# A change to a kernel

A Trainium2 kernel in raw Bass. Each change is traced through the code before it is run; then its result is given, and at the end why.

## The inputs

From the reference program:

~~~python
D_MODEL = 1024
BATCH = 1
SEQ = 512
DEPTH = 2
GRID_W = 64
CTX_LEN = 256
HEAD_DIM = 64
D_MIX = D_MODEL
A_HEADS = D_MIX // (2 * HEAD_DIM)
A_DIM = A_HEADS * HEAD_DIM
B_Q_HEADS = D_MIX // (2 * HEAD_DIM)
B_KV_HEADS = max(1, B_Q_HEADS // 4)
B_Q_DIM = B_Q_HEADS * HEAD_DIM
B_KV_DIM = B_KV_HEADS * HEAD_DIM
C_HEADS = D_MIX // HEAD_DIM
C_DIM = C_HEADS * HEAD_DIM
EVEN_SPLITS = (3 * A_DIM, A_DIM, A_HEADS, A_HEADS, A_HEADS, A_HEADS, B_Q_DIM, B_KV_DIM, B_KV_DIM)
IN_EVEN = sum(EVEN_SPLITS)
IN_ODD = 3 * C_DIM
SHORT_CONV = 3
DELTA_CHUNK = 64
Q_BLOCK = 128
NA_ROWS_MAX = 8
NA_COLS = 16
ROPE_THETA = 10000.0
N_EXPERTS = 16
EXPERT_FF = D_MODEL
EC_CAPACITY = 2
N_EVEN = (DEPTH + 1) // 2
N_ODD = DEPTH // 2
EPS = 1e-6
F32 = jnp.float32
kernel_name = 'hybrid_deltanet_gqa_natten_ecmoe_dit'
~~~

The reference program's inputs, by name, type and shape:

~~~text
x: float32 [1, 512, 1024]
c: float32 [1, 1024]
ctx: float32 [1, 256, 1024]
c_ctx: float32 [1024]
ada_w: float32 [2, 1024, 6144]
ada_b: float32 [2, 6144]
ln1_g: float32 [2, 1024]
ln2_g: float32 [2, 1024]
even_w_in: float32 [1, 1024, 2848]
even_conv_w: float32 [1, 3, 1536]
even_a_log: float32 [1, 2, 8]
even_dt_bias: float32 [1, 2, 8]
even_out_norm_g: float32 [1, 64]
even_q_norm_g: float32 [1, 64]
even_k_norm_g: float32 [1, 64]
even_w_out: float32 [1, 1024, 1024]
odd_w_in: float32 [1, 1024, 3072]
odd_rpb: float32 [1, 16, 15, 31]
odd_w_out: float32 [1, 1024, 1024]
router_w: float32 [2, 1024, 16]
expert_w_gate: float32 [2, 16, 1024, 1024]
expert_w_up: float32 [2, 16, 1024, 1024]
expert_w_down: float32 [2, 16, 1024, 1024]
final_norm_g: float32 [1024]
~~~

## The kernel

This version passes the check below. Parts that the changes do not touch are left out, as marked.

~~~python
from contextlib import ExitStack
import numpy as np
import concourse.bass as bass
from concourse import mybir
from concourse.alu_op_type import AluOpType as ALU
ACT = mybir.ActivationFunctionType
AX = mybir.AxisListType.X
F32 = mybir.dt.float32
P = 128
D = 1024
KT = D // P
CTX, LAT = 256, 512
TOK = CTX + LAT
CT, LT = CTX // P, LAT // P
NT = CT + LT
HD = 64
AH = 8
OH = 16
NE = 16
CAP_L, CAP_C = 2 * LAT // NE, 2 * CTX // NE
EPS = 1e-6
RING = 8
PADL = 64
AW = CTX + 2 * PADL + LAT
LO = CTX + PADL
# ... lines 26 to 44 left out
    sel = np.zeros((P, 8, P), np.float32)
# ... lines 46 to 103 left out
def bc(ap, shape):
    return ap.broadcast_to(shape)
def build(nc, t, out):
    ctx = ExitStack()
    with ctx:
# ... lines 109 to 112 left out
        ps = ctx.enter_context(nc.psum_tensor("ps", [P, 8, 512], F32))
        hs = sb("h", NT * D)
        H = hs[:, :].rearrange("p (t d) -> p t d", t=NT)
        ring_t = sb("ring", RING * D)
        ring = ring_t[:, :].rearrange("p (u n) -> p u n", u=RING)
        base_t = sb("base", 321)
        IDENT, ONES, SLOT, PIDX = base_t[:, 0:P], base_t[:, P:2 * P], base_t[:, 256:320], base_t[:, 320:321]
        gate_t = sb("gates", 4 * D)
        GATE = gate_t[:, :].rearrange("p (w v n) -> p w v n", w=2, v=2)
        modT_t = sb("modT", 2 * 6 * KT)
        modT = modT_t[:, :].rearrange("p (v i k) -> p v i k", v=2, i=6)
# ... lines 124 to 128 left out
        AT = scale_t[:, :].rearrange("p (w v k) -> p w v k", w=2, v=2)
        stat_t = sb("stats", 32)
        eps_t = sb("eps", 2)
        EPSC, ONE = eps_t[:, 0:1], eps_t[:, 1:2]
        WORK = 52900 - NT * D - RING * D - 321 - 4 * D - 96 - 256 - 32 - 32 - 32 - 2 - 1536
        rows_sb = sb("modrows", 3 * 512)
        work = sb("work", WORK)
        def region(first, words, pattern=None, **kw):
            assert first + words <= WORK, (first, words, WORK)
            ap = work[:, first:first + words]
# ... lines 139 to 146 stand in the diff
        stream = []
        def add(kind, *args):
            stream.append((kind, args))
            return len(stream) - 1
        def landed(pe, u):
            pe.wait_ge(w_land[u % RING], 16 * (u // RING + 1))
            return ring[:, u % RING, :]
# ... lines 154 to 159 left out
        ada1_in = sem("ada1_in")
# ... lines 161 to 167 left out
        ROWS = rows_t[:, :].rearrange("p (r n) -> p r n", r=3)
        SEL = region(25000, 8 * P, "p (s m) -> p s m", s=8)
# ... lines 170 to 186 left out
        def ada_finish_pe(pe, l):
            pe.wait_ge(rows_ok, 3 * LB(l) + 2)
            for r in range(2):
                for m in range(4):
                    tr = pe.transpose(ps[:, 3 + r, m * P:(m + 1) * P], ROWS[:, r, m * P:(m + 1) * P], IDENT)
# ... lines 192 to 213 left out
        def ada_finish_dve(dve, l, step):
            dve.wait_ge(modT_mm, 1 * LB(l) + 1)
            for r in range(2):
                for m in range(4):
                    for a in range(2):
                        src = ps[:, 3 + r, m * P:(m + 1) * P].rearrange("p (g b v) -> p g b v", g=2, b=2)
# ... lines 220 to 230 left out
        NORMS = ["n1_0", "n2_0", "n1_1", "n2_1"]
# ... lines 232 to 294 left out
        A = region(0, KT * AW, "p (k t) -> p k t", k=KT)
        XN = region(7168, NT * D, "p (t d) -> p t d", t=NT)
        JUNK = region(13312, 2 * D, "p (b d) -> p b d", b=2)
        QKB = region(7168, NT * 640, "p (t n) -> p t n", t=NT)
        VB = region(11008, NT * P, "p (t n) -> p t n", t=NT)
# ... lines 300 to 313 left out
        PT = region(24648, 2 * TOK, "p (b n) -> p b n", b=2)
# ... lines 315 to 349 left out
        gq_s, gq_max, gq_exp, gq_tr, gq_pta, gq_ptd, gq_pv, gq_o, gq_rinv = (sem(n) for n in (
            "gq_s", "gq_max", "gq_exp", "gq_tr", "gq_pta", "gq_ptd", "gq_pv", "gq_o", "gq_rinv"))
# ... lines 352 to 485 left out
        def btrans_pe(pe):
            for tt in range(NT):
# ... lines 488 to 494 left out
                for c in range(5):
                    tr = pe.transpose(ps[:, b + c // 4, c % 4 * P:(c % 4 + 1) * P], QKB[:, tt, c * P:(c + 1) * P], IDENT)
# ... lines 497 to 503 left out
        def btrans_act(act):
            act.wait_ge(qtp_zero, 1)
            for tt in range(NT):
# ... lines 507 to 509 left out
                nc.scalar.copy(KTB[:, tt * P:(tt + 1) * P], ps[:, 2 * (tt % 2) + 1, 0:P]).then_inc(bqt_act, 1)
        ITEMS = 8 * NT
        def keys(n):
            return CTX if n // 8 < CT else TOK
        def gqa_pe(pe):
            pe.wait_ge(bqt_dve, NT)
            pe.wait_ge(bqt_act, NT)
            def scores(n):
                if n >= 2:
                    pe.wait_ge(gq_exp, n - 1)
                b, q = 2 * (n % 2), QTP[:, n % 8, n // 8 * P:(n // 8 + 1) * P]
                mm = pe.matmul(ps[:, b, 0:min(512, keys(n))], q, KTB[:, 0:min(512, keys(n))], start=True, stop=True)
# ... lines 522 to 527 stand in the diff
                    scores(n + 1)
                pe.wait_ge(gq_exp, n + 1)
                if n >= 1:
                    pe.wait_ge(gq_pta, n)
                    pe.wait_ge(gq_ptd, n)
                nk = keys(n) // P
                for c in range(nk):
                    bank, col = (4 + c // 4, c % 4 * P) if nk > 2 else (4 + c, 0)
                    tr = pe.transpose(ps[:, bank, col:col + P], PB[:, n % 2, c * P:(c + 1) * P], IDENT)
                tr.then_inc(gq_tr, 1)
                if n % 16 == 0 and n >= 16:
                    pe.wait_ge(rows_ok, 3 + n // 16)
                if n == 0:
# ... lines 541 to 555 stand in the diff
                if n >= 2:
                    dve.wait_ge(gq_pv, n - 1)
                m = 512 if keys(n) > CTX else P
                nc.vector.tensor_copy(PT[:, n % 2, 0:m], ps[:, 4, 0:m]).then_inc(gq_ptd, 1)
            def tile_out(tt):
                dve.wait_ge(gq_exp, 8 * tt + 8)
                nc.vector.reciprocal(RINV[:, 8 * tt:8 * tt + 8], RSUM[:, 8 * tt:8 * tt + 8]).then_inc(gq_rinv, 1)
                dve.wait_ge(gq_rinv, tt + 1)
                dve.wait_ge(gq_pv, 8 * tt + 8)
                nc.vector.tensor_tensor(
                    YC[:, tt, 512:1024].rearrange("p (e s d) -> p s e d", e=2, d=HD),
                    ps[:, 6, :].rearrange("p (s e d) -> p s e d", e=2, d=HD),
                    bc(RINV[:, 8 * tt:8 * tt + 8].rearrange("p (s e) -> p s e", e=2).unsqueeze(3), [P, 4, 2, HD]),
                    ALU.mult).then_inc(gq_o, 1)
            for n in range(ITEMS + 1):
                if n < ITEMS:
# ... lines 572 to 574 left out
                    nc.vector.tensor_reduce(NEGM[:, n % 2:n % 2 + 1],
                                            ps[:, 2 * (n % 2):2 * (n % 2) + 2, :].rearrange("p b n -> p (b n)")[:, 0:keys(n)],
# ... lines 577 to 586 stand in the diff
                    act.wait_ge(gq_max, n + 1)
                    if n >= 2:
                        act.wait_ge(gq_tr, n - 1)
                    nc.scalar.activation(PB[:, n % 2, 0:keys(n)],
                                         ps[:, 2 * (n % 2):2 * (n % 2) + 2, :].rearrange("p b n -> p (b n)")[:, 0:keys(n)],
                                         ACT.Exp, bias=NEGM[:, n % 2:n % 2 + 1],
                                         accum_out=RSUM[:, n:n + 1]).then_inc(gq_exp, 1)
                if n >= 1:
                    m = n - 1
                    act.wait_ge(gq_tr, m + 1)
                    if m >= 2:
                        act.wait_ge(gq_pv, m - 1)
                    if keys(m) > CTX:
                        nc.scalar.copy(PT[:, m % 2, 512:768], ps[:, 5, 0:256]).then_inc(gq_pta, 1)
                    else:
                        nc.scalar.copy(PT[:, m % 2, P:2 * P], ps[:, 5, 0:P]).then_inc(gq_pta, 1)
        XS = region(16200, 2 * XW, "p (b n) -> p b n", b=2)
        CV = region(16200 + 2 * XW, 2 * XW, "p (b n) -> p b n", b=2)
        CC = region(7168, 3 * TOK, "p (b n) -> p b n", b=3)
        QKVT = region(20900, NT * 3 * 512, "p (t n) -> p t n", t=NT)
        cv_zero, cv_x, cv_c, cv_s, cv_tr, cv_outd, cv_outa, cv_xc = (sem(n) for n in (
            "cv_zero", "cv_x", "cv_c", "cv_s", "cv_tr", "cv_outd", "cv_outa", "cv_step"))
        def conv_pe(pe):
            def back(c):
# ... lines 611 to 615 left out
                for tt in range(NT):
                    bank, col = (b, (tt - CT) * P) if tt >= CT else (b + 1, tt * P)
                    tr = pe.transpose(ps[:, bank, col:col + P], CC[:, c % 3, tt * P:(tt + 1) * P], IDENT)
# ... lines 619 to 685 left out
        VLO = region(7168, 1024, "p (m n) -> p m n", m=32)
        NB = region(8192, 1024, "p (c r) -> p c r", c=32)
        T64 = region(8192, 1024, "p (t h n) -> p t h n", t=2, h=8)
        WB = region(9216, 1024, "p (i c) -> p i c", i=32)
        VUP = region(10240, 1024, "p (m n) -> p m n", m=32)
# ... lines 691 to 694 left out
        S = region(30504, 1024, "p (d q n) -> p d q n", d=2, q=4)
        DO = heads(31528, HD)
        ATB = region(0, 2048, "p (b h n) -> p b h n", b=2, h=8)
        RR, VN = heads(2048, HD), heads(2560, HD)
# ... lines 699 to 1131 left out
        og_sq, og_ss, og_rt, og_ok, yt_tr, yt_ok, yt_oka, h_back, op_mm, op_ok, op_x = (sem(n) for n in (
            "og_sq", "og_ss", "og_rt", "og_ok", "yt_tr", "yt_ok", "yt_oka", "h_back", "op_mm", "op_ok", "op_x"))
# ... lines 1134 to 1159 left out
        def yt_pe(pe):
            pe.wait_ge(og_ok, NT)
            for k in range(KT):
# ... lines 1163 to 1165 left out
                for tt in range(NT):
                    bank, col = (2 * (k % 2) + 1, tt * P) if tt < CT else (2 * (k % 2), (tt - CT) * P)
                    tr = pe.transpose(ps[:, bank, col:col + P], YC[:, tt, k * P:(k + 1) * P], IDENT)
# ... lines 1169 to 1178 left out
        def outproj_pe(pe, u0, tiles, ycols, mm_sem, ok_sem, base=0):
            for j in range(2 * len(tiles)):
                tt, half = tiles[j // 2], j % 2
# ... lines 1182 to 1192 left out
        def outproj_dve(dve, u0, tiles, mm_sem, prod_sem, ok_sem, w, PROD, base=0):
            n = 2 * len(tiles)
            for j in range(n + 1):
                if j < n:
                    tt, half = tiles[j // 2], j % 2
                    if j < n - 1:
                        dve.wait_ge(mm_sem, max(base - 1, 0) + j + 1)
                    else:
                        dve.wait_ge(w_free, u0 + KT)
                    v = 1 if tt < CT else 0
                    nc.vector.tensor_tensor(PROD[:, j % 4, :], ps[:, 4 + j % 4, :], GATE[:, w, v, half * 512:half * 512 + 512],
                                            ALU.mult).then_inc(ok_sem, 1)
                if j >= 1:
                    tt, half = tiles[(j - 1) // 2], (j - 1) % 2
                    dve.wait_ge(ok_sem, base + j)
                    hh = H[:, tt, half * 512:half * 512 + 512]
                    nc.vector.tensor_tensor(hh, hh, PROD[:, (j - 1) % 4, :], ALU.add).then_inc(prod_sem, 1)
        XM = region(0, NT * D, "p (t d) -> p t d", t=NT)
# ... lines 1211 to 1238 stand in the diff
            return range(NT) if l == 0 else range(CT, NT)
        def pick_pe(pe, l):
            n = NORMS[2 * l + 1]
            pe.wait_ge(mo["wr"], 16 * (l + 1))
# ... lines 1243 to 1250 left out
            mm.then_inc(mo["lg"], 1)
            pe.wait_ge(mo["aff"], l + 1)
            for tt in tiles_of(l):
                if tt < CT:
                    tr = pe.transpose(ps[0:C0 + NE, 6, tt * P:(tt + 1) * P], AFFC[:, tt, :], IDENT)
                else:
                    tr = pe.transpose(ps[0:NE, 5, (tt - CT) * P:(tt - CT + 1) * P], AFF[:, tt, :], IDENT)
            tr.then_inc(mo["aft"], 1)
            pe.wait_ge(mo["sid"], 2 * l + 2)
            n = C0 + NE if l == 0 else NE
            pe.transpose(ps[:, 4, 0:n], PICKF[0:n, :], IDENT[0:n, 0:n])
            pe.transpose(ps[:, 5, 0:n], TOPS[0:n, :], IDENT[0:n, 0:n]).then_inc(mo["sidt"], 1)
        def pick_act(act, l):
            t0 = tiles_of(l)[0]
            act.wait_ge(mo["sm_sub"], l + 1)
# ... lines 1266 to 1274 stand in the diff
            last.then_inc(mo["ste"], 1)
        def pick_dve(dve, l, step):
            t0, n = tiles_of(l)[0], len(tiles_of(l))
            rows = C0 + NE if l == 0 else NE
            dve.wait_ge(mo["lg"], l + 1)
# ... lines 1280 to 1294 left out
            nc.vector.tensor_tensor(AFF[:, CT:, :], LG[:, CT:, :], bc(MX[:, 2, CT:NT].unsqueeze(2), [P, LT, NE]),
                                    ALU.mult).then_inc(mo["aff"], 1)
            dve.wait_ge(mo["aft"], l + 1)
            if l == 0:
                nc.vector.tensor_copy(ROWS0[C0:C0 + NE, 0:CTX], ps[C0:C0 + NE, 6, 0:CTX])
            step(nc.vector.tensor_copy(ROWS0[0:NE, :], ps[0:NE, 5, 0:LAT]))
            for r in range(CAP_L // 8):
                some = slice(0, rows if r < CAP_C // 8 else NE)
                row, top, pick = ROWS0[some, :], TOPS[some, 8 * r:8 * r + 8], PICKU[some, 8 * r:8 * r + 8]
                step(nc.vector.max(top, row))
                last = nc.vector.max_index(pick, top, row)
                if r + 1 < CAP_L // 8:
# ... lines 1307 to 1496 stand in the diff
                    for k in range(KT):
                        for e in range(2):
                            j = u0 + 16 * m + 2 * k + e
                            sp.wait_ge(w_free, j - RING + 1 + p * 48)
                            src = t[name][l].rearrange("(q e) r n -> q e r n", e=2)
                            src = src[bass.ds(p, 1), e, k * P:(k + 1) * P, :].rearrange("q r n -> (q r) n")
                            sp.dma_start(ring[:, j % RING, :], src).then_inc(w_land[j % RING], 16)
        U_MOE = [len(stream), 0]
# ... lines 1505 to 1508 left out
        for kind in ("oq", "ok", "wv", "wout1"):
            for c in range(KT):
                add(kind, c)
        U_MOE[1] = len(stream) + OFF
        AO = region(0, KT * AW, "p (k t) -> p k t", k=KT)
        QO = region(7168, OH * LAT, "p (h t) -> p h t", h=OH)
# ... lines 1515 to 1519 left out
        OP = region(4096, 2 * 512, "p (b n) -> p b n", b=2)
        OPT = region(5120, 2 * 512, "p (b n) -> p b n", b=2)
        OPROD = region(0, 4 * 512, "p (b n) -> p b n", b=4)
        OB = region(29696, 2 * 512, "p (b n) -> p b n", b=2)
# ... lines 1524 to 1526 left out
        YO = QO
# ... lines 1528 to 1615 left out
            def values(n):
                j, h, g = n // OH, n % OH, n // 8
                pe.wait_ge(gq_pta, GB0 + n + 1)
                if n % 8 == 0 and g >= 2:
                    pe.wait_ge(gq_o, GO0 + g - 1)
                for c in range(4):
                    m = c if c < 2 else CT + j + c - 2
                    mm = pe.matmul(ps[:, 5 + g % 2, n % 8 * HD:(n % 8 + 1) * HD], OPT[:, n % 2, c * P:(c + 1) * P],
                                   VO[:, m, h * HD:(h + 1) * HD], start=(c == 0), stop=(c == 3))
                mm.then_inc(gq_pv, 1)
# ... lines 1626 to 1643 left out
        def oatt_dve(dve, step):
# ... lines 1645 to 1654 left out
            def turned(g):
                dve.wait_ge(o_yt, g + 1)
                j, half = g // 2, g % 2
                nc.vector.tensor_copy(YO[:, 4 * half:4 * half + 4, j * P:(j + 1) * P],
                                      ps[:, 7, :].rearrange("p (k n) -> p k n", k=4)).then_inc(o_yc, 1)
# ... lines 1660 to 1676 left out
        def rows_dve(dve):
            dve.wait_ge(o_yc, OITEMS // 8)
            for i in range(LT):
                src = YO[:, 0:KT, :].rearrange("p k (c r) -> p k r c", r=8)[:, :, 2 * i:2 * i + 2, :]
# ... lines 1681 to 1708 left out
        def odd_dve(dve, step):
# ... lines 1710 to 1717 left out
            outproj_dve(dve, U_OUT1, list(range(CT, NT)), op_mm, op_x, op_ok, 0, OPROD, OP0)
            dve.wait_ge(op_x, OP0 + 2 * LT)
        def odd_act(act):
            ada_finish_act(act, 1)
            norm_act(act, "n1_1", range(NT), OJUNK, True, 0, AO,
                     lambda act, i: act.wait_ge(mp["back"], 32))
# ... lines 1724 to 1731 stand in the diff
                if q >= 4:
                    pool.wait_ge(gq_max, GB0 + 4 * (q - 4) + 4)
                j = q // 4
                kind = (0, 1, 1, 2)[j]
                pool.dma_start(BIAS[:, q % 4], t["bias"][kind, :, 4 * (q % 4):4 * (q % 4) + 4, :]).then_inc(o_bias[q % 4], 16)
        FIN = region(0, LT * D, "p (t d) -> p t d", t=LT)
        def final_act(act):
            act.wait_ge(mp["back"], 48)
            for i in range(LT):
                if i >= 2:
                    act.wait_ge(sq_ok, 3 * NT + LT + i - 1)
# ... lines 1743 to 1755 left out
        def stream_units(sp, lo, hi, off):
            for u in range(lo, hi):
                kind, args = stream[u]
# ... lines 1759 to 1809 left out
        def _(pe):
# ... lines 1811 to 1827 left out
            pe.wait_ge(gq_exp, ITEMS)
            pe.wait_ge(gq_o, NT)
# ... lines 1830 to 1833 left out
            pe.wait_ge(yt_ok, KT)
            pe.wait_ge(yt_oka, KT)
# ... lines 1836 to 1846 stand in the diff
            nc.vector.memset(EPSC, EPS)
            nc.vector.memset(ONE, 1.0).then_inc(dve_eps, 1)
            nc.vector.memset(A[:, :, CTX:LO], 0.0)
            nc.vector.memset(A[:, :, LO + LAT:AW], 0.0)
# ... lines 1851 to 1864 left out
            dve.wait_ge(h_back, 32)
            outproj_dve(dve, U_OUT0, list(range(NT)), op_mm, op_x, op_ok, 0, PROD)
# ... lines 1867 to 1877 stand in the diff
            act.wait_ge(small_in, 32)
            act.wait_ge(sT_zero, 1)
            nc.scalar.activation(sT[:, :, 0:2], cT.rearrange("p (k v) -> p k v", v=2), ACT.Silu).then_inc(s_silu, 1)
# ... lines 1881 to 1893 left out
            gated_act(act)
            yt_act(act)
# ... lines 1896 to 1907 stand in the diff
            nc.gpsimd.memset(sT_t[:, :], 0.0).then_inc(sT_zero, 1)
            pool.wait_ge(am_ok, KT)
# ... lines 1910 to 1913 left out
            pool.dma_start(rows_t[:, :], t["adab"][1]).then_inc(ada1_in, 16)
# ... lines 1915 to 1918 left out
            pool.dma_start(H[:, 0:CT, :], t["ctx"].rearrange("(t p) d -> p t d", p=P)).then_inc(h_back, 16)
            pool.dma_start(H[:, CT:NT, :], t["x"].rearrange("(t p) d -> p t d", p=P)).then_inc(h_back, 16)
# ... lines 1921 to 1932 stand in the diff
    arrays = lay_out({name: np.asarray(value) for name, value in inputs.items()})
    nc = _bacc.Bacc("TRN2", target_bir_lowering=False, num_devices=1)
    t = {name: nc.dram_tensor(name, list(value.shape), F32, kind="ExternalInput").ap() for name, value in arrays.items()}
    out = nc.dram_tensor("out", [LAT, D], F32, kind="ExternalOutput").ap()
    build(nc, t, out)
    result = _run(nc, [arrays], core_ids=[0])
    return result.results[0]["out"].reshape(1, LAT, D)
~~~

## The check

Each version is built for the chip and then run in the instruction-level simulator with its race detector on. The run must end, and the outputs must be finite and agree with the reference within bounds. A version can fail by a data race, a semaphore race, a deadlock, NaN or inf, wrong values, a read of memory that it has not written, or a refusal by the build. The simulator fills memory that was never written with NaN and refuses most reads of bytes that still belong to an earlier tile.

## Change 1, to the kernel above

~~~diff
--- before.py
+++ after.py
@@ -139,8 +139,7 @@
             return ap.rearrange(pattern, **kw) if pattern else ap
         gb_rows = nc.dram_tensor("gb_rows", [32, TOK], F32, kind="Internal").ap()
         xm_rows = nc.dram_tensor("xm_rows", [TOK, D], F32, kind="Internal").ap()
-        hl_rows = nc.dram_tensor("hl_rows", [LAT, D], F32, kind="Internal").ap()
-        hc_rows = nc.dram_tensor("hc_rows", [CTX, D], F32, kind="Internal").ap()
+        h_rows = nc.dram_tensor("h_rows", [TOK, D], F32, kind="Internal").ap()
         attn_rows = nc.dram_tensor("attn_rows", [2 * NT, P, AH * P], F32, kind="Internal").ap()
         w_land = [sem(f"w_land{s}") for s in range(RING)]
         w_free = sem("w_free")
@@ -522,6 +521,16 @@
                 if keys(n) > 512:
                     mm = pe.matmul(ps[:, b + 1, 0:keys(n) - 512], q, KTB[:, 512:keys(n)], start=True, stop=True)
                 mm.then_inc(gq_s, 1)
+            def values(n):
+                nk, kv = keys(n) // P, n % 2
+                pe.wait_ge(gq_pta, n + 1)
+                pe.wait_ge(gq_ptd, n + 1)
+                if n % 8 == 0 and n >= 8:
+                    pe.wait_ge(gq_o, n // 8)
+                for c in range(nk):
+                    mm = pe.matmul(ps[:, 6, n % 8 * HD:(n % 8 + 1) * HD], PT[:, n % 2, c * P:(c + 1) * P],
+                                   VB[:, c, kv * HD:(kv + 1) * HD], start=(c == 0), stop=(c == nk - 1))
+                mm.then_inc(gq_pv, 1)
             scores(0)
             for n in range(ITEMS):
                 if n + 1 < ITEMS:
@@ -541,15 +550,9 @@
                     pe.wait_ge(g_act, 1)
                     pe.wait_ge(g_rowT, 1)
                 ada_matmuls(pe, 1, n, 7)
-                pe.wait_ge(gq_pta, n + 1)
-                pe.wait_ge(gq_ptd, n + 1)
-                if n % 8 == 0 and n >= 8:
-                    pe.wait_ge(gq_o, n // 8)
-                kv = n % 2
-                for c in range(nk):
-                    mm = pe.matmul(ps[:, 6, n % 8 * HD:(n % 8 + 1) * HD], PT[:, n % 2, c * P:(c + 1) * P],
-                                   VB[:, c, kv * HD:(kv + 1) * HD], start=(c == 0), stop=(c == nk - 1))
-                mm.then_inc(gq_pv, 1)
+                if n >= 1:
+                    values(n - 1)
+            values(ITEMS - 1)
         def gqa_dve(dve, step):
             def copy_p(n):
                 dve.wait_ge(gq_tr, n + 1)
@@ -577,10 +580,11 @@
                                             AX, ALU.max, negate=True).then_inc(gq_max, 1)
                 if n >= 1:
                     copy_p(n - 1)
-                if n >= 1 and n % 8 == 0:
+                if n >= 9 and n % 8 == 1:
                     tile_out(n // 8 - 1)
                 if n >= 1 and n % 16 == 0:
                     ada_rows_dve(dve, 1, n // 16 - 1, 7)
+            tile_out(NT - 1)
         def gqa_act(act):
             for n in range(ITEMS + 1):
                 if n < ITEMS:
@@ -1211,28 +1215,35 @@
         AM = region(6144, KT * AW, "p (k t) -> p k t", k=KT)
         MJ = region(13312, 2 * D, "p (b d) -> p b d", b=2)
         XP = region(6144, 1024, "p (k s) -> p k s", k=KT)
-        XSC = region(7168, 512, "p (k s) -> p k s", k=KT)
-        HID, HIDC = region(7680, D), region(8704, D)
+        HID = region(7680, D)
         HT = region(9728, 1024, "p (k s) -> p k s", k=KT)
-        HTC = region(10752, 512, "p (k s) -> p k s", k=KT)
-        SIL, SILC = region(26624, D), region(27648, D)
+        SIL = region(26624, D)
         WR = region(28672, KT * NE, "p (k e) -> p k e", k=KT)
         LG, AFF = (region(28800 + 96 * i, 96, "p (t e) -> p t e", t=NT) for i in range(2))
         MX = region(29088, 24, "p (w t) -> p w t", w=4)
-        XG, XGC = region(13312, D), region(14336, D)
-        YL0, YC0 = region(18432, D), region(19456, D)
+        CAP = CAP_L + CAP_C
+        XP0 = region(6144, KT * 2 * CAP, "p (k e s) -> p k e s", k=KT, e=2)
+        HID0 = region(7680, 2 * D, "p (e n) -> p e n", e=2)
+        HT0 = region(9728, KT * 2 * CAP, "p (k e s) -> p k e s", k=KT, e=2)
+        XG0 = region(13312, 2 * D, "p (e n) -> p e n", e=2)
+        XG = region(13312, D)
+        GATE0 = region(15360, D)
+        Y0 = region(18432, 2 * D, "p (e n) -> p e n", e=2)
+        YL0 = region(18432, D)
+        SIL0 = region(26624, 2 * D, "p (e n) -> p e n", e=2)
         TOPS = region(20480, 2 * CAP_L)
         PICKF = region(20608, 2 * CAP_L)
         PICKU = region(20736, CAP_L).bitcast(mybir.dt.uint32)
-        TOKL, TOKC = (region(20800 + 8 * i, 8).bitcast(mybir.dt.uint32) for i in range(2))
-        WSL, WSC = region(20816, 8), region(20824, 8)
-        TOKH, TOKX = (region(20832 + NE * i, NE).bitcast(mybir.dt.uint32) for i in range(2))
+        TOKL = region(20800, 8).bitcast(mybir.dt.uint32)
+        WSL = region(20808, 8)
+        TOK0 = region(20816, NE).bitcast(mybir.dt.uint32)
+        W0 = region(20832, NE)
         AFFC = region(20880, CT * 48, "p (t e) -> p t e", t=CT)
         ROWS0 = region(29128, LAT)
         C0 = 32
         MOE = "wr lg sm_sub sm_exp aff aft sid sidt sg ste".split()
         mo = {n: sem("mo_" + n) for n in MOE}
-        pair_sems = ("x_mm xs sil hid ht_mm ht yl xsc htc yc got stored addl addc back").split()
+        pair_sems = ("x_mm xs sil hid ht_mm ht yl got stored added back gate0").split()
         mp = {n: sem("mp_" + n) for n in pair_sems}
         NPAIR = NE // 2
         def tiles_of(l):
@@ -1266,9 +1277,9 @@
             nc.scalar.activation(LG[:, t0:, :], LG[:, t0:, :], ACT.Exp).then_inc(mo["sm_exp"], 1)
             act.wait_ge(mo["sidt"], l + 1)
             if l == 0:
-                for e in range(2):
-                    r = slice(CAP_C * e, CAP_C * e + CAP_C)
-                    nc.scalar.copy(WSC[r, :], ps[r, 5, C0 + e:C0 + NE:2])
+                nc.scalar.copy(W0[0:CAP_L, :], ps[0:CAP_L, 5, 0:NE])
+                nc.scalar.copy(W0[CAP_L:CAP, :], ps[CAP_L:CAP, 5, C0:C0 + NE]).then_inc(mo["ste"], 1)
+                return
             for e in range(2):
                 r = slice(CAP_L * e, CAP_L * e + CAP_L)
                 last = nc.scalar.copy(WSL[r, :], ps[r, 5, e:NE:2])
@@ -1307,190 +1318,234 @@
                     step(nc.vector.match_replace(row, top, row, -1.0))
             step(last)
             if l == 0:
-                nc.vector.tensor_copy(TOPS[C0:C0 + NE, CAP_C:2 * CAP_C], TOPS[C0:C0 + NE, 0:CAP_C])
-                twice = bc(PICKU[C0:C0 + NE, 0:CAP_C].unsqueeze(1), [NE, 2, CAP_C])
-                nc.vector.tensor_copy(PICKF[C0:C0 + NE, 0:2 * CAP_C].rearrange("p (e s) -> p e s", e=2), twice)
+                nc.vector.tensor_copy(TOPS[C0:C0 + NE, CAP_L:CAP], TOPS[C0:C0 + NE, 0:CAP_C])
+                nc.vector.tensor_copy(PICKF[C0:C0 + NE, CAP_L:CAP], PICKU[C0:C0 + NE, 0:CAP_C])
             nc.vector.tensor_copy(TOPS[0:NE, CAP_L:2 * CAP_L], TOPS[0:NE, 0:CAP_L]).then_inc(mo["sid"], 1)
             twice = bc(PICKU[0:NE, :].unsqueeze(1), [NE, 2, CAP_L])
             nc.vector.tensor_scalar(PICKF[0:NE, :].rearrange("p (e s) -> p e s", e=2), twice, float(CTX), None, ALU.add) \
                 .then_inc(mo["sid"], 1)
             dve.wait_ge(mo["sidt"], l + 1)
-            for e in range(2):
-                r = slice(CAP_L * e, CAP_L * e + CAP_L)
-                nc.vector.tensor_copy(TOKL[r, :], ps[r, 4, e:NE:2])
-                if l == 0:
-                    r = slice(CAP_C * e, CAP_C * e + CAP_C)
-                    nc.vector.tensor_copy(TOKC[r, :], ps[r, 4, C0 + e:C0 + NE:2])
             if l == 0:
-                nc.vector.tensor_copy(TOKX[0:CAP_C, :], ps[0:CAP_C, 4, C0:C0 + NE])
-            nc.vector.tensor_scalar(TOKH[0:CAP_L, :], ps[0:CAP_L, 4, 0:NE], float(-CTX), None, ALU.add).then_inc(mo["sg"], 1)
+                nc.vector.tensor_copy(TOK0[CAP_L:CAP, :], ps[CAP_L:CAP, 4, C0:C0 + NE])
+            else:
+                for e in range(2):
+                    r = slice(CAP_L * e, CAP_L * e + CAP_L)
+                    nc.vector.tensor_copy(TOKL[r, :], ps[r, 4, e:NE:2])
+            nc.vector.tensor_copy(TOK0[0:CAP_L, :], ps[0:CAP_L, 4, 0:NE]).then_inc(mo["sg"], 1)
         def rows_sync(sp, l):
             for n, i in enumerate(tiles_of(l)):
                 sp.wait_ge(op_x, OP0 * l + 2 * n + 2)
-                to = hc_rows[i * P:(i + 1) * P, :] if i < CT else hl_rows[(i - CT) * P:(i - CT + 1) * P, :]
-                sp.dma_start(to, H[:, i, :]).then_inc(mp["stored"], 16)
+                sp.dma_start(h_rows[i * P:(i + 1) * P, :], H[:, i, :]).then_inc(mp["stored"], 16)
             for n, i in enumerate(tiles_of(l)):
                 sp.wait_ge(xn_ok, before(NORMS[2 * l + 1])[1] + n + 1)
                 sp.dma_start(xm_rows[i * P:(i + 1) * P, :], XM[:, i, :]).then_inc(mp["stored"], 16)
-        def turned(l, p):
-            return 2 * p + 1 if l == 0 else 2 * NPAIR + p + 1
-        def siluds(l, p):
-            return 2 * p + 2 if l == 0 else 2 * NPAIR + p + 1
-        def hidden(l, p, part):
-            return 3 * p + part + 1 if l == 0 else 3 * NPAIR + 2 * p + part + 1
-        def moe_pe(pe, l, u0):
-            def product(p, m, lat_src, ctx_src, bank, bank_c):
+        def weights(pe, u0, m, k, p):
+            us = []
+            for e in range(2):
+                j = u0 + 16 * m + 2 * k + e
+                pe.wait_ge(w_land[j % RING], 16 * (j // RING + 1) + p * (16 * 48 // RING))
+                us.append(ring[:, j % RING, :])
+            return us
+        def at(picks):
+            return bass.IndirectOffsetOnAxis(ap=picks, axis=0)
+        def wide(bank, k):
+            return ps[:, bank + k // 5, k % 5 * CAP:(k % 5 + 1) * CAP]
+        def moe0_pe(pe, u0):
+            def product(p, m, src, bank):
                 for k in range(KT):
-                    us = []
+                    us = weights(pe, u0, m, k, p)
                     for e in range(2):
-                        j = u0 + 16 * m + 2 * k + e
-                        pe.wait_ge(w_land[j % RING], 16 * (j // RING + 1) + p * (16 * 48 // RING))
-                        us.append(ring[:, j % RING, :])
+                        if m == 2 and k == 0:
+                            pe.wait_ge(mp["ht"], 4 * p + 2 * e + 2)
+                        for n in range(2):
+                            mm = pe.matmul(ps[0:CAP, bank + 2 * e + n, :], src[:, k, e, :], us[e][:, n * 512:(n + 1) * 512],
+                                           start=(k == 0), stop=(k == KT - 1))
+                        mm.then_inc(w_free, 1)
+            def turn_tokens(p):
+                pe.wait_ge(mp["got"], 32 * p + 32)
+                for e in range(2):
+                    for k in range(KT):
+                        tr = pe.transpose(wide(2 * e, k), XG0[0:CAP, e, k * P:(k + 1) * P], IDENT[0:CAP, 0:CAP])
+                    tr.then_inc(mp["x_mm"], 1)
+            def pair(p):
+                pe.wait_ge(mp["xs"], p + 1)
+                product(p, 0, XP0, 0)
+                if p > 0:
+                    pe.wait_ge(mp["yl"], 2 * p)
+                product(p, 1, XP0, 4)
+                if p + 1 < NPAIR:
+                    pe.wait_ge(mp["sil"], 2 * p + 2)
+                    turn_tokens(p + 1)
+                for e in range(2):
+                    for k in range(KT):
+                        if k % 4 == 0:
+                            pe.wait_ge(mp["hid"], 4 * p + 2 * e + k // 4 + 1)
+                        tr = pe.transpose(wide(4 + 2 * e, k), HID0[0:CAP, e, k * P:(k + 1) * P], IDENT[0:CAP, 0:CAP])
+                        if k == 4 or k == KT - 1:
+                            tr.then_inc(mp["ht_mm"], 1)
+                product(p, 2, HT0, 4)
+            pe.wait_ge(mo["ste"], 1)
+            pe.wait_ge(mo["sg"], 1)
+            turn_tokens(0)
+            for p in range(NPAIR):
+                pair(p)
+            pe.wait_ge(mp["yl"], 2 * NPAIR)
+        def moe0_act(act, u0):
+            for p in range(NPAIR):
+                act.wait_ge(w_free, u0 + 16 + p * 48)
+                for e in range(2):
+                    nc.scalar.activation(SIL0[0:CAP, e, :].rearrange("p (b n) -> p b n", b=2), ps[0:CAP, 2 * e:2 * e + 2, :],
+                                         ACT.Silu).then_inc(mp["sil"], 1)
+                for e in range(2):
+                    for b in range(2):
+                        act.wait_ge(mp["ht_mm"], 4 * p + 2 * e + b + 1)
+                        k = slice(0, 5) if b == 0 else slice(5, KT)
+                        n = k.stop - k.start
+                        nc.scalar.copy(HT0[:, k, e, :], ps[:, 4 + 2 * e + b, 0:n * CAP].rearrange("p (k s) -> p k s", k=n)) \
+                            .then_inc(mp["ht"], 1)
+            act.wait_ge(mp["added"], 32 * NPAIR)
+            for r, c in ((slice(CT, NT), slice(CTX, TOK)), (slice(0, CT), slice(0, CTX))):
+                act.dma_start(H[:, r, :], h_rows[c, :].rearrange("(t p) d -> p t d", p=P)).then_inc(mp["back"], 16)
+        def moe0_dve(dve, u0):
+            def tokens(p):
+                dve.wait_ge(mp["x_mm"], 2 * p + 2)
+                both = ps[:, 0:4, :].rearrange("p (e b) n -> p e b n", e=2)
+                for k in range(KT):
+                    for v, c in ((0, slice(0, CAP_L)), (1, slice(CAP_L, CAP))):
+                        src = both[:, :, k // 5, k % 5 * CAP + c.start:k % 5 * CAP + c.stop]
+                        last = nc.vector.tensor_scalar(XP0[:, k, :, c], src, AT[:, 1, v, k:k + 1], modT[:, v, 3, k:k + 1],
+                                                       ALU.mult, ALU.add)
+                last.then_inc(mp["xs"], 1)
+            tokens(0)
+            for p in range(NPAIR):
+                dve.wait_ge(w_free, u0 + 32 + p * 48)
+                for e in range(2):
+                    dve.wait_ge(mp["sil"], 2 * p + e + 1)
+                    for half in range(2):
+                        c = slice(512 * half, 512 * half + 512)
+                        nc.vector.tensor_tensor(HID0[0:CAP, e, c], ps[0:CAP, 4 + 2 * e + half, :], SIL0[0:CAP, e, c], ALU.mult) \
+                            .then_inc(mp["hid"], 1)
+                if p + 1 < NPAIR:
+                    tokens(p + 1)
+                dve.wait_ge(w_free, u0 + 48 + p * 48)
+                if p == 0:
+                    dve.wait_ge(mo["ste"], 1)
+                    dve.wait_ge(mp["gate0"], 2)
+                else:
+                    dve.wait_ge(mp["added"], 32 * p)
+                for e in range(2):
+                    nc.vector.scalar_tensor_tensor(Y0[0:CAP, e, :].rearrange("p (b n) -> p b n", b=2),
+                                                   ps[0:CAP, 4 + 2 * e:6 + 2 * e, :], W0[0:CAP, 2 * p + e:2 * p + e + 1],
+                                                   GATE0[0:CAP].rearrange("p (b n) -> p b n", b=2), ALU.mult, ALU.mult) \
+                        .then_inc(mp["yl"], 1)
+        def moe0_pool(pool):
+            def gather(p):
+                for e in range(2):
+                    pool.indirect_dma_start(XG0[0:CAP, e, :], None, xm_rows, at(TOK0[0:CAP, 2 * p + e:2 * p + e + 1])) \
+                        .then_inc(mp["got"], 16)
+            pool.wait_ge(op_x, 2 * NT)
+            nc.gpsimd.tensor_copy(GATE0[0:CAP_L], GATE[0:CAP_L, 1, 0, :]).then_inc(mp["gate0"], 1)
+            nc.gpsimd.tensor_copy(GATE0[CAP_L:CAP], GATE[CAP_L:CAP, 1, 1, :]).then_inc(mp["gate0"], 1)
+            pool.wait_ge(mp["gate0"], 2)
+            pool.wait_ge(mp["stored"], 2 * 16 * NT)
+            pool.wait_ge(mo["sg"], 1)
+            gather(0)
+            pool.dma_start(SEL, t["sel"].rearrange("p (s m) -> p s m", s=8)).then_inc(ada1_in, 16)
+            for p in range(NPAIR):
+                if p + 1 < NPAIR:
+                    pool.wait_ge(mp["x_mm"], 2 * p + 2)
+                    gather(p + 1)
+                for e in range(2):
+                    pool.wait_ge(mp["yl"], 2 * p + e + 1)
+                    if p + e > 0:
+                        pool.wait_ge(mp["added"], 16 * (2 * p + e))
+                    pool.indirect_dma_start(h_rows, at(TOK0[0:CAP, 2 * p + e:2 * p + e + 1]), Y0[0:CAP, e, :], None,
+                                            compute_op=ALU.add).then_inc(mp["added"], 16)
+        def moe_pe(pe, u0):
+            def product(p, m, src, bank):
+                for k in range(KT):
+                    us = weights(pe, u0, m, k, p)
                     for n in range(2):
                         for e in range(2):
-                            mm = pe.matmul(ps[64 * e:64 * e + 64, bank + n, :], lat_src[:, k, 64 * e:64 * e + 64],
+                            mm = pe.matmul(ps[64 * e:64 * e + 64, bank + n, :], src[:, k, 64 * e:64 * e + 64],
                                            us[e][:, n * 512:(n + 1) * 512], start=(k == 0), stop=(k == KT - 1))
-                            if l == 1 and n == 1:
+                            if n == 1:
                                 mm.then_inc(w_free, 1)
-                    if l == 0:
-                        for n in range(2):
-                            for e in range(2):
-                                mm = pe.matmul(ps[32 * e:32 * e + 32, bank_c + n, :], ctx_src[:, k, 32 * e:32 * e + 32],
-                                               us[e][:, n * 512:(n + 1) * 512], start=(k == 0), stop=(k == KT - 1))
-                                if n == 1:
-                                    mm.then_inc(w_free, 1)
             def turn_tokens(p):
-                pe.wait_ge(mp["got"], 32 * p + 32 if l == 0 else 32 * NPAIR + 16 * p + 16)
+                pe.wait_ge(mp["got"], 32 * NPAIR + 16 * p + 16)
                 for k in range(KT):
                     tr = pe.transpose(ps[:, k // 4, k % 4 * P:(k % 4 + 1) * P], XG[:, k * P:(k + 1) * P], IDENT)
                 tr.then_inc(mp["x_mm"], 1)
-                if l == 0:
-                    for k in range(KT):
-                        tr = pe.transpose(ps[:, 4, k * 64:(k + 1) * 64], XGC[0:64, k * P:(k + 1) * P], IDENT[0:64, 0:64])
-                    tr.then_inc(mp["x_mm"], 1)
             def pair(p):
-                pe.wait_ge(mp["xs"], NPAIR * l + p + 1)
-                if l == 0:
-                    pe.wait_ge(mp["xsc"], p + 1)
-                product(p, 0, XP, XSC, 0, 4)
+                pe.wait_ge(mp["xs"], NPAIR + p + 1)
+                product(p, 0, XP, 0)
                 if p > 0:
-                    pe.wait_ge(mp["yl"], NPAIR * l + p)
-                    if l == 0:
-                        pe.wait_ge(mp["yc"], p)
-                product(p, 1, XP, XSC, 2, 6)
+                    pe.wait_ge(mp["yl"], 2 * NPAIR + p)
+                product(p, 1, XP, 2)
                 if p + 1 < NPAIR:
-                    pe.wait_ge(mp["sil"], siluds(l, p))
+                    pe.wait_ge(mp["sil"], 2 * NPAIR + p + 1)
                     turn_tokens(p + 1)
                 for half in range(2):
-                    pe.wait_ge(mp["hid"], hidden(l, p, half))
+                    pe.wait_ge(mp["hid"], 4 * NPAIR + 2 * p + half + 1)
                     for k in range(4 * half, 4 * half + 4):
                         tr = pe.transpose(ps[:, 2 + half, k % 4 * P:(k % 4 + 1) * P], HID[:, k * P:(k + 1) * P], IDENT)
                     tr.then_inc(mp["ht_mm"], 1)
-                if l == 0:
-                    pe.wait_ge(mp["hid"], hidden(l, p, 2))
-                    for k in range(KT):
-                        tr = pe.transpose(ps[:, 6, k * 64:(k + 1) * 64], HIDC[0:64, k * P:(k + 1) * P], IDENT[0:64, 0:64])
-                    tr.then_inc(mp["ht_mm"], 1)
-                    pe.wait_ge(mp["htc"], p + 1)
-                pe.wait_ge(mp["ht"], 2 * NPAIR * l + 2 * p + 2)
-                product(p, 2, HT, HTC, 2, 6)
-            pe.wait_ge(mo["ste"], l + 1)
-            pe.wait_ge(mo["sg"], l + 1)
+                pe.wait_ge(mp["ht"], 4 * NPAIR + 2 * p + 2)
+                product(p, 2, HT, 2)
+            pe.wait_ge(mo["ste"], 2)
+            pe.wait_ge(mo["sg"], 2)
             turn_tokens(0)
             for p in range(NPAIR):
                 pair(p)
-            pe.wait_ge(mp["yl"], NPAIR * (l + 1))
-            if l == 0:
-                pe.wait_ge(mp["yc"], NPAIR)
-        def moe_act(act, l, u0):
-            def tokens(p):
-                if l == 0:
-                    act.wait_ge(mp["x_mm"], turned(l, p) + 1)
-                    for k in range(KT):
-                        last = nc.scalar.activation(XSC[:, k, :], ps[:, 4, k * 64:(k + 1) * 64], ACT.Identity,
-                                                    scale=AT[:, 1, 1, k:k + 1], bias=modT[:, 1, 3, k:k + 1])
-                    last.then_inc(mp["xsc"], 1)
-            tokens(0)
+        def moe_act(act, u0):
             for p in range(NPAIR):
                 act.wait_ge(w_free, u0 + 16 + p * 48)
                 nc.scalar.activation(SIL.rearrange("p (b n) -> p b n", b=2), ps[:, 0:2, :], ACT.Silu).then_inc(mp["sil"], 1)
-                if l == 0:
-                    nc.scalar.activation(SILC[0:64].rearrange("p (b n) -> p b n", b=2), ps[0:64, 4:6, :], ACT.Silu) \
-                        .then_inc(mp["sil"], 1)
                 for half in range(2):
-                    act.wait_ge(mp["ht_mm"], hidden(l, p, half))
+                    act.wait_ge(mp["ht_mm"], 4 * NPAIR + 2 * p + half + 1)
                     nc.scalar.copy(HT[:, 4 * half:4 * half + 4, :].rearrange("p k s -> p (k s)"), ps[:, 2 + half, :]) \
                         .then_inc(mp["ht"], 1)
-                if p + 1 < NPAIR:
-                    tokens(p + 1)
-            act.wait_ge(mp["addl"], 32 * NPAIR * (l + 1))
-            act.dma_start(H[:, CT:NT, :], hl_rows.rearrange("(t p) d -> p t d", p=P)).then_inc(mp["back"], 16)
-            if l == 0:
-                act.wait_ge(mp["addc"], 32 * NPAIR)
-                act.dma_start(H[:, 0:CT, :], hc_rows.rearrange("(t p) d -> p t d", p=P)).then_inc(mp["back"], 16)
-        def moe_dve(dve, l, u0):
+            act.wait_ge(mp["added"], 64 * NPAIR)
+            act.dma_start(H[:, CT:NT, :], h_rows[CTX:TOK, :].rearrange("(t p) d -> p t d", p=P)).then_inc(mp["back"], 16)
+        def moe_dve(dve, u0):
             def tokens(p):
-                dve.wait_ge(mp["x_mm"], turned(l, p))
+                dve.wait_ge(mp["x_mm"], 2 * NPAIR + p + 1)
                 for k in range(KT):
                     last = nc.vector.tensor_scalar(XP[:, k, :], ps[:, k // 4, k % 4 * P:(k % 4 + 1) * P],
                                                    AT[:, 1, 0, k:k + 1], modT[:, 0, 3, k:k + 1], ALU.mult, ALU.add)
                 last.then_inc(mp["xs"], 1)
             tokens(0)
             for p in range(NPAIR):
-                dve.wait_ge(mp["sil"], siluds(l, p))
+                dve.wait_ge(mp["sil"], 2 * NPAIR + p + 1)
                 dve.wait_ge(w_free, u0 + 32 + p * 48)
                 for half in range(2):
                     c = slice(512 * half, 512 * half + 512)
                     nc.vector.tensor_tensor(HID[:, c], ps[:, 2 + half, :], SIL[:, c], ALU.mult).then_inc(mp["hid"], 1)
-                if l == 0:
-                    nc.vector.tensor_tensor(HIDC[0:64].rearrange("p (b n) -> p b n", b=2), ps[0:64, 6:8, :],
-                                            SILC[0:64].rearrange("p (b n) -> p b n", b=2), ALU.mult).then_inc(mp["hid"], 1)
-                    dve.wait_ge(mp["ht_mm"], hidden(l, p, 2))
-                    nc.vector.tensor_copy(HTC.rearrange("p k s -> p (k s)"), ps[:, 6, :]).then_inc(mp["htc"], 1)
                 if p + 1 < NPAIR:
                     tokens(p + 1)
                 dve.wait_ge(w_free, u0 + 48 + p * 48)
                 if p == 0:
-                    dve.wait_ge(mo["ste"], l + 1)
+                    dve.wait_ge(mo["ste"], 2)
                 else:
-                    dve.wait_ge(mp["addl"], 32 * (NPAIR * l + p))
-                    if l == 0:
-                        dve.wait_ge(mp["addc"], 32 * p)
+                    dve.wait_ge(mp["added"], 32 * (NPAIR + p))
                 nc.vector.scalar_tensor_tensor(YL0.rearrange("p (b n) -> p b n", b=2), ps[:, 2:4, :], WSL[:, p:p + 1],
                                                GATE[:, 1, 0, :].rearrange("p (b n) -> p b n", b=2), ALU.mult, ALU.mult) \
                     .then_inc(mp["yl"], 1)
-                if l == 0:
-                    nc.vector.scalar_tensor_tensor(YC0[0:64].rearrange("p (b n) -> p b n", b=2), ps[0:64, 6:8, :],
-                                                   WSC[0:64, p:p + 1],
-                                                   GATE[0:64, 1, 1, :].rearrange("p (b n) -> p b n", b=2), ALU.mult, ALU.mult) \
-                        .then_inc(mp["yc"], 1)
-        def moe_pool(pool, l):
-            def at(picks):
-                return bass.IndirectOffsetOnAxis(ap=picks, axis=0)
+        def moe_pool(pool):
             def gather(p):
                 pool.indirect_dma_start(XG, None, xm_rows, at(TOKL[:, p:p + 1])).then_inc(mp["got"], 16)
-                if l == 0:
-                    pool.indirect_dma_start(XGC[0:64], None, xm_rows, at(TOKC[0:64, p:p + 1])).then_inc(mp["got"], 16)
-            pool.wait_ge(mp["stored"], 16 * (2 * NT if l == 0 else 2 * NT + 2 * LT))
-            pool.wait_ge(mo["sg"], l + 1)
+            pool.wait_ge(mp["stored"], 16 * (2 * NT + 2 * LT))
+            pool.wait_ge(mo["sg"], 2)
             gather(0)
-            if l == 0:
-                pool.dma_start(SEL, t["sel"].rearrange("p (s m) -> p s m", s=8)).then_inc(ada1_in, 16)
             for p in range(NPAIR):
                 if p + 1 < NPAIR:
-                    pool.wait_ge(mp["x_mm"], turned(l, p) + (1 if l == 0 else 0))
+                    pool.wait_ge(mp["x_mm"], 2 * NPAIR + p + 1)
                     gather(p + 1)
-                done = NPAIR * l + p
+                pool.wait_ge(mp["yl"], 2 * NPAIR + p + 1)
                 for e in range(2):
-                    r = slice(CAP_L * e, CAP_L * e + CAP_L)
-                    pool.wait_ge(mp["yl"], done + 1) if e == 0 else pool.wait_ge(mp["addl"], 32 * done + 16)
-                    pool.indirect_dma_start(hl_rows, at(TOKH[0:CAP_L, 2 * p + e:2 * p + e + 1]), YL0[r], None, compute_op=ALU.add) \
-                        .then_inc(mp["addl"], 16)
-                    if l == 0:
-                        r = slice(CAP_C * e, CAP_C * e + CAP_C)
-                        pool.wait_ge(mp["yc"], p + 1) if e == 0 else pool.wait_ge(mp["addc"], 32 * p + 16)
-                        pool.indirect_dma_start(hc_rows, at(TOKX[0:CAP_C, 2 * p + e:2 * p + e + 1]), YC0[r], None,
-                                                compute_op=ALU.add).then_inc(mp["addc"], 16)
+                    pool.wait_ge(mp["added"], 32 * (NPAIR + p) + 16 * e)
+                    pool.indirect_dma_start(h_rows, at(TOK0[0:CAP_L, 2 * p + e:2 * p + e + 1]), YL0[64 * e:64 * e + 64], None,
+                                            compute_op=ALU.add).then_inc(mp["added"], 16)
         def moe_sync(sp, l, u0):
             with sp.Fori(0, NPAIR) as p:
                 for m, name in enumerate(("expert_w_gate", "expert_w_up", "expert_w_down")):
@@ -1724,8 +1779,7 @@
             oproj_act(act)
             oatt_act(act)
         def odd_pool(pool):
-            pool.wait_ge(mp["addl"], 32 * NPAIR)
-            pool.wait_ge(mp["addc"], 32 * NPAIR)
+            pool.wait_ge(mp["added"], 32 * NPAIR)
             nc.gpsimd.memset(QO, 0.0).then_inc(o_zero, 1)
             pool.wait_ge(w_free, U_OV + KT)
             for q in range(OITEMS // 4):
@@ -1836,11 +1890,11 @@
             outproj_pe(pe, U_OUT0, list(range(NT)), lambda tt: lambda k: YT[:, k, tt * P:(tt + 1) * P], op_mm, op_ok)
             norm_pe(pe, "n2_0", range(NT), XM, True)
             pick_pe(pe, 0)
-            moe_pe(pe, 0, U_MOE[0])
+            moe0_pe(pe, U_MOE[0])
             odd_pe(pe)
             norm_pe(pe, "n2_1", range(CT, NT), XM, False)
             pick_pe(pe, 1)
-            moe_pe(pe, 1, U_MOE[1])
+            moe_pe(pe, U_MOE[1])
         @block.vector
         def _(dve):
             step = Chain(dve, dve_step)
@@ -1867,11 +1921,11 @@
             dve.wait_ge(op_x, 2 * NT)
             norm_dve(dve, "n2_0", range(NT), XM, 1, AM)
             pick_dve(dve, 0, step)
-            moe_dve(dve, 0, U_MOE[0])
+            moe0_dve(dve, U_MOE[0])
             odd_dve(dve, step)
             norm_dve(dve, "n2_1", range(CT, NT), XM, 1, AM)
             pick_dve(dve, 1, step)
-            moe_dve(dve, 1, U_MOE[1])
+            moe_dve(dve, U_MOE[1])
             final_dve(dve)
         @block.scalar
         def _(act):
@@ -1896,12 +1950,12 @@
             norm_act(act, "n2_0", range(NT), MJ, True, 1, AM,
                      lambda act, i: act.wait_ge(op_x, 2 * i + 2))
             pick_act(act, 0)
-            moe_act(act, 0, U_MOE[0])
+            moe0_act(act, U_MOE[0])
             odd_act(act)
             norm_act(act, "n2_1", range(CT, NT), MJ, False, 1, AM,
                      lambda act, i: act.wait_ge(op_x, OP0 + 2 * i + 2))
             pick_act(act, 1)
-            moe_act(act, 1, U_MOE[1])
+            moe_act(act, U_MOE[1])
             final_act(act)
         @block.gpsimd
         def _(pool):
@@ -1921,12 +1975,12 @@
             pool.wait_ge(gate_ok, 4)
             pool.wait_ge(w_free, U_MOE[0])
             pool.dma_start(WR, t["router"][0].rearrange("p (k e) -> p k e", k=KT)).then_inc(mo["wr"], 16)
-            moe_pool(pool, 0)
+            moe0_pool(pool)
             odd_pool(pool)
             pool.wait_ge(op_mm, OP0)
             pool.dma_start(FING, t["fin_g"].partition_broadcast(P)).then_inc(fin_in, 16)
             pool.dma_start(WR, t["router"][1].rearrange("p (k e) -> p k e", k=KT)).then_inc(mo["wr"], 16)
-            moe_pool(pool, 1)
+            moe_pool(pool)
 def kernel(**inputs):
     import concourse.bacc as _bacc
     from concourse.bass_utils import run_bass_kernel_spmd as _run
~~~

### Trace

1. Hunks in order.
 - DRAM: `hl_rows` and `hc_rows` become one `h_rows` [768, 1024].
 - `gqa_pe`: the value product moves into `values(n)`, issued one item later; bank 6, `gq_pv`, `gq_o`.
 - `gqa_dve`: `tile_out` moves to n % 8 == 1, with a last call after the loop.
 - Regions: the layer-0 tiles are merged (`XP0`, `HID0`, `HT0`, `XG0`, `Y0`, `SIL0`, `TOK0`, `W0`) and `GATE0` is new.
 - Semaphores: `added` replaces `addl`/`addc`; `gate0` is new.
 - `pick_act` and `pick_dve`: layer 0 writes `W0` and `TOK0` with context on partitions 64:96.
 - MoE: on PE, ACT, DVE and Pool, layer 0 gets `moe0_*` and `moe_*` now serves layer 1 only.
 - `odd_pool` and the engine call sites follow.

2. GQA, first trips. PE n=0: scores(1), transposes(0), no values. n=1: `gq_exp` 2, `gq_pta` 1, `gq_ptd` 1, transposes(1), values(0), which needs the same copies. Could transposes(1) overwrite banks 4 and 5 before copy 0? The waits for `gq_pta`/`gq_ptd` ≥ n close it. `PT[n%2]`: copy 2 waits `gq_pv` 1, which is values(0), issued at PE n=1, before transposes(2). No cycle.

3. GQA, the tile boundary. values(7) is issued at PE n=8. DVE at n=9 reduces item 9 (scores(9) issued at PE n=8), runs copy_p(8) (`gq_tr` 9, `gq_pv` 7), then tile_out(0) (`gq_pv` 8). PE at n=9 issues scores(10), which needs exp(8), then needs exp(9) and copies of 8, transposes(9), then values(8) waiting `gq_o` 1. DVE passes copy_p(8) before tile_out(0), so nothing is circular. values(8) cannot touch bank 6 before tile_out(0) ends.

4. GQA, n=16 and the end. PE at n=16 waits `rows_ok` 4; DVE at n=16 needs only transposes(15) and values(13) before `ada_rows_dve`, both earlier. Last: n=41 gives tile_out(4); n=48 gives copy_p(47) and the ada rows; then tile_out(5) waits `gq_pv` 48 from values(47). values(40), at PE n=41, waits `gq_o` 5 from tile_out(4). Six increments meet `gq_o` ≥ NT.

5. Regions. `XP0` 6144–7680, `HID0` –9728, `HT0` 9728–11264, `XG0` 13312–15360, `Y0` 18432–20480, `SIL0` 26624–28672: each the extent that the latent and context pair had. `TOKL` 20800, `WSL` 20808, `TOK0` 20816, `W0` 20832–20848, all below `AFFC` at 20880. `GATE0` 15360–16384 is the only new span. `MJ` ends at 15360 and `AM` at 13312. Do earlier users remain there? Pool first waits `op_x` ≥ 2*NT = 12, the last add of the layer-0 output projection, so its matmuls and products are done. Other tenants of that span are in lines left out.

6. Picks. With l=0, `vector.max` fills rows 0:48, columns 0:32; the context copy moves to columns 64:96, and `PICKF[32:48]` gets only 64:96. Does transposing 48 rows meet unwritten words in columns 0:64? Before the change, rows 16:32 of `PICKF` were written by no printed line and fed the same transpose, as were context columns 64:128. Their initialisation likely lies in left-out lines 1280–1294 or earlier; a narrower initialisation exactly missing the new words is not shown. Outputs used: `ps[0:64, ., 0:16]` and `ps[64:96, ., 32:48]`, matching columns 0:64 of latent rows and 64:96 of context rows. Latent picks carry +256, context picks none, so both index `h_rows` and `xm_rows` correctly. Partition starts 0 and 64 are quadrant starts.

7. Layer-0 PE banks. `wide(2*e, k)` packs five 96-column blocks (480 of 512) in one bank and three in the next: banks 0–1 for e=0, 2–3 for e=1. `tokens` reads `both[:, :, k // 5, ...]`, the same places. `product` 0 overwrites 0–3 after `xs`; turn_tokens(p+1) overwrites them after `sil` 2p+2. `product` 1 writes 4–7 after `yl` 2p. Each accumulation owns a bank, so `start` clears only that bank's flags, which fits the zero region in the Trainium skill's PSUM page.

8. Hidden transposes. For e=0, k=0..3 write bank 4 after `hid` 4p+1, whose read was bank 4; k=4 also goes to bank 4 but reads `HID0` column 512 onward, and the k%4==0 wait demands 4p+2. k=5..7 write bank 5, already read. `ht_mm` rises at k=4 and k=7; ACT waits 4p+2e+b+1 and copies 5 or 3 blocks. `product` 2 waits `ht` 4p+2 for e=0 and 4p+4 for e=1 before banks 6–7. Bank conflicts close.

9. Reuse across pairs. `HID0` at p+1 follows `w_free` u0+32+48(p+1), behind PE's transposes of p. `XP0` at p+1 follows product 1 of p. `SIL0` at p+1 follows product 0 of p+1, which waited `xs` p+2, issued after DVE read `SIL0`. `HT0` at p+1 follows `ht_mm` of p+1, behind product 2 of p. `Y0` at p+1 follows `added` 32(p+1).

10. Weight counts. One `w_free` increment per (k, e), after both halves: 16 per product, 48 per pair, in stream order j = u0+16m+2k+e. At p=7 the last is u0+384, as `moe_sync` expects with p*48.

11. Gathers and scatters. `got` reaches 32p+32 by two gathers; `XG0` is rewritten after `x_mm` 2p+2. Each scatter waits `yl` 2p+e+1 and all earlier `added`. The Trainium skill's DMA page warns that accumulates on the same bytes need a semaphore wait between them and that indices in one DMA must be unique: the wait is there, and context indices below 256 cannot meet latent ones from 256. `stored` 192 is 12 DMAs of 16, before the first read or add.

12. `GATE0`: Pool copies `GATE[0:64,1,0]` and `GATE[64:96,1,1]`, both SBUF, after `gate_ok` 4 in its own queue. DVE waits `gate0` 2 and `ste` before first use. `scalar_tensor_tensor` has one PSUM tensor input, which is legal for VectorE.

13. Layer 1 offsets. Totals after layer 0: `x_mm` 16, `sil` 16, `hid` 32, `ht_mm` 32, `ht` 32, `yl` 16, `xs` 8, `got` 256, `added` 256, `stored` 192. The new waits start from 2, 2, 4, 4, 4, 2, 1 times NPAIR, 32*NPAIR, 32*NPAIR and 16*2*NT. Final `added` 64*NPAIR = 512. `ste` rises once per layer despite the `return`. `back` is 32, then 48. The latent-only scatters use `TOK0[0:64]` with +256 into `h_rows`, and ACT reads rows 256:768.

14. Deadlock over pairs: PE in pair p waits `got` for p+1; Pool issues that gather after scatters of p-1, whose `yl` needs only product 2 of p-1. DVE does tokens(p+1) before `yl` of p, and PE turns p+1 before hidden transposes, so the order agrees.

15. Nothing fails in the printed lines. The riskiest new access is the `GATE0` write over 15360–16384, closed by `pool.wait_ge(op_x, 2 * NT)` and, for its reader, `dve.wait_ge(mp["gate0"], 2)`. The remaining doubt is hidden tenants and the unseen initialisation of `PICKF`. A pass is forecast.

Verdict before the run: it passes the check (chance of passing: 84 in 100).

### Result

The version passed the check. It also gave the right result on a Trainium2 chip.

## Why change 1 passed

A near version failed with a data race:

~~~text
RaceCondition: Single-core race (core 0)
WRITE(work_sb) without proper synchronization with prior op READ(work_sb) which is DVE instruction #727, but this WRITE is only synchronized with DVE instructions through #722.
Prior Instruction I-10607 : DVE TensorTensor wait:S[op_ok]>=9 out=[dt.float32@h_sb_set+4096:[[6144, 128], [1, 512]]] in=[dt.float32@h_sb_set+4096:[[6144, 128], [1, 512]], dt.float32@work_sb_set+16200:[[32161, 128], [1, 512]]] op=AluOpType.add  update:S[op_x]++1
Current Instruction I-13268 :  PL TensorCopy out=[dt.float32@work_sb_set+15360:[[32161, 64], [1, 1024]]] in=[dt.float32@gates_sb_set+2048:[[4096, 64], [1, 1024]]]  update:S[mp_gate0]++1
~~~

From that version to this one:

~~~diff
--- before.py
+++ after.py
@@ -1444,6 +1444,8 @@
                     pool.indirect_dma_start(XG0[0:CAP, e, :], None, xm_rows, at(TOK0[0:CAP, 2 * p + e:2 * p + e + 1])) \
                         .then_inc(mp["got"], 16)
+            pool.wait_ge(op_x, 2 * NT)
             nc.gpsimd.tensor_copy(GATE0[0:CAP_L], GATE[0:CAP_L, 1, 0, :]).then_inc(mp["gate0"], 1)
             nc.gpsimd.tensor_copy(GATE0[CAP_L:CAP], GATE[CAP_L:CAP, 1, 1, :]).then_inc(mp["gate0"], 1)
+            pool.wait_ge(mp["gate0"], 2)
             pool.wait_ge(mp["stored"], 2 * 16 * NT)
             pool.wait_ge(mo["sg"], 1)
~~~

The riskiest access is the new Pool write of `GATE0 = region(15360, D)`, words 15360 to 16384. No earlier printed MoE tile held that span. The message shows a product buffer of the output projection at word 16200. The DVE add in `outproj_dve` that waits `op_ok` ≥ 9 has j = 9. It reads slot (9 - 1) % 4 = 0, words 16200 to 16712, so the overlap is words 16200 to 16384.

The near version lacked `pool.wait_ge(op_x, 2 * NT)`. Its Pool `tensor_copy` was ordered only behind DVE #722, while the add is #727, and the run ended as a data race. The wait on `stored` stood after the copies, too late to protect them.

Here Pool waits for `op_x` 12. `outproj_dve` raises `op_x` once per add for j = 1 to 12, so every read of that buffer is complete before `GATE0` is written. The reader is held by `dve.wait_ge(mp["gate0"], 2)`.

The rule comes from the message: a write needs synchronization with the prior read of the same bytes on another engine. The Trainium skill's overview likewise calls unsynchronized access to the same memory a real hazard. The message does not show what the second added line, `pool.wait_ge(mp["gate0"], 2)`, prevents. The near version on a chip: not run. This version gave the right result there.

The trace in hindsight. The forecast was right. Step 5 decided it: it singled out `GATE0` as the new span and closed it with `op_x` ≥ 12; step 15 repeats that.

Step 4 is false in "needs only transposes(15) and values(13)": at n=16 DVE first reduces item 16, so it also needs scores(16), issued at PE n=15; no cycle follows.

Step 5 is false in "Other tenants of that span are in lines left out": `XS = region(16200, 2 * XW, ...)` is printed and starts inside the span.

The address of the output projection's product buffer was left out; the near version's message gives 16200. Step 6 left the initialisation of `PICKF` open in left-out lines; the pass shows that no failure comes from it in this run.

Step 14 is false in "needs only product 2 of p-1": for p ≥ 2 the DVE also waits for `added` 32(p-1), which the scatters of p-2 raise; Pool issued those earlier, so no cycle follows there either.

To carry over. When a change places a tile in words that the replaced tiles did not use, find the last reader of those words on every other engine and check that the first writer waits for that reader's completion before the write.
